# A change to a kernel

A Trainium2 kernel in raw Bass. Each change is traced through the code before it is run; then its result is given, and at the end why.

## The inputs

From the reference program:

~~~python
D_MODEL = 1024
BATCH = 1
SEQ = 1024
DEPTH = 1
DEC_BATCH = 8
DEC_SEQ = 4
PAST_LEN = 1024
PAGE_SIZE = 128
PLE_DIM = 256
GROUP_W = D_MODEL // 4
CONV_W = 3
POOL_WINDOWS = (2, 4, 8, 16)
POOL_GW = GROUP_W // len(POOL_WINDOWS)
POOL_BUF = max(POOL_WINDOWS) - 1
DSA_HEADS = 4
DSA_HD = GROUP_W // DSA_HEADS
IDX_HEADS = 8
IDX_HD = 64
IDX_SCALE = IDX_HEADS ** -0.5 * IDX_HD ** -0.5
TOPK_MAX = 256
DIFF_HEADS = 4
DIFF_VD = GROUP_W // DIFF_HEADS
DIFF_QD = DIFF_VD // 2
D_FF = 2816
Q_BLOCK = 128
EPS = 1e-6
SPLIT_SIZES = (GROUP_W, GROUP_W, GROUP_W,
               GROUP_W,
               DSA_HEADS * DSA_HD, DSA_HD, DSA_HD,
               IDX_HEADS * IDX_HD, IDX_HEADS, IDX_HD,
               DIFF_HEADS * 2 * DIFF_QD, DIFF_HEADS * 2 * DIFF_QD, DIFF_HEADS * DIFF_VD)
D_IN = sum(SPLIT_SIZES)
kernel_name = 'hymba_style_hybrid_decode_step'
~~~

The reference program's inputs, by name, type and shape:

~~~text
x_prompt: float32 [1, 1024, 1024]
x_sample: float32 [8, 4, 1024]
state_conv_a: float32 [1, 8, 2, 256]
state_pool: float32 [1, 8, 15, 256]
state_ffn: float32 [1, 8, 2, 2816]
cache_c_k: float32 [80, 1, 128, 64]
cache_c_v: float32 [80, 1, 128, 64]
cache_c_idx: float32 [80, 1, 128, 64]
cache_d_k: float32 [80, 1, 128, 4, 64]
cache_d_v: float32 [80, 1, 128, 4, 64]
page_table: int32 [8, 8]
p_prompt: float32 [1, 1, 1024, 256]
p_sample: float32 [1, 8, 4, 256]
norm_mix: float32 [1, 1024]
w_in: float32 [1, 1024, 2760]
conv_a: float32 [1, 3, 256]
pool_maps: float32 [1, 4, 64, 64]
pool_scale: float32 [1, 256]
diff_lambda: float32 [1, 4, 32]
diff_subln: float32 [1, 64]
w_out: float32 [1, 1024, 1024]
norm_ffn: float32 [1, 1024]
w_gate: float32 [1, 1024, 2816]
w_up: float32 [1, 1024, 2816]
conv_ffn: float32 [1, 3, 2816]
w_down: float32 [1, 2816, 1024]
norm_ple: float32 [1, 1024]
w_ple_gate: float32 [1, 1024, 1024]
w_ple: float32 [1, 256, 1024]
norm_final: float32 [1024]
~~~

## The kernel

This version passes the check below. Parts that the changes do not touch are left out, as marked.

~~~python
import math
from contextlib import ExitStack
import numpy as np
import concourse.bass as bass
from concourse import mybir
P = 128
D = 1024
KC = D // P
SEQ, DB, DT = 1024, 8, 4
NS = DB * DT
NT = SEQ + NS
QT = SEQ // P
# ... lines 13 to 27 left out
TA = 3
NA = TA * P
NB = NT - NA
# ... lines 31 to 43 left out
TILES = list(range(TA, QT))
# ... lines 45 to 73 left out
PARAM, PARAM_N = layout([("g_mix", KC), ("g_ffn", KC), ("g_ple", KC), ("g_final", KC), ("conv_a", 6),
                         ("pool_scale", 2), ("conv_ffn", FC * 3), ("subln", 1)])
def ff_block(kind, f, half=0):
# ... lines 77 to 80 left out
QUANTA = [("pa", n, 0, 24, n) for n in range(NZ)]
# ... lines 82 to 90 left out
    for kind in ("g", "u"):
# ... lines 92 to 119 left out
NQ = len(QUANTA)
# ... lines 121 to 125 left out
for kind in PROMPT:
    ITEMS += [(kind, i, h) for i in range(TA) for h in range(4)]
# ... lines 128 to 148 left out
UNITS = [(i, a, min(512, (i + 1) * P - a), p) for i in [TA - 1] + TILES for a in range(0, (i + 1) * P, 512) for p in range(4)]
# ... lines 150 to 159 left out
TILE_UNITS = {i: 1 + max(u for u in range(NU) if UNITS[u][0] == i) for i in [TA - 1] + TILES}
# ... lines 161 to 203 left out
for n in range(NZ, NQ):
    kind, f, c = QUANTA[n][:3]
    last = limit(n + 2)
    if kind in ("pb", "out", "d"):
# ... lines 208 to 245 left out
A_STAGE_AT = stage_places(A_STAGES, 3, ITEMS.index(("dsa", TA - 1, 0)), (1, 2))
B_STAGE_AT = stage_places(B_STAGES, SIDX_STEP + 1, DSA_B, (1, 2, 3))
MISC_AT = {0: [("v", t) for t in range(TA)], 3: [("maps", 0, 0), ("maps", 1, 0)]}
# ... lines 249 to 251 left out
for t in range(TA, QT + 1):
    MISC_AT.setdefault(V_STEP + t - TA, []).append(("v", t))
# ... lines 254 to 256 left out
WCOL_STEP = V_STEP + QT - TA + 1
# ... lines 258 to 278 left out
    kind, i, h = ITEMS[n]
# ... lines 280 to 295 left out
def build(nc, d):
# ... lines 297 to 299 left out
    with ExitStack() as ctx:
# ... lines 301 to 304 left out
        AT_H = 0
        AT_XA = AT_H + KC * NT
# ... lines 307 to 309 left out
        AT_TN = AT_W + 6 * KC * P
# ... lines 311 to 320 left out
        H = at("H", [P, KC, NT], AT_H)
        xh_a, xl_a = at("xh_a", [P, KC, NA], AT_XA, f32r), at("xl_a", [P, KC, NA], AT_XA + KC * NA, f32r)
# ... lines 323 to 329 left out
        TN_a, TN_b = at("TN_a", [P, 3, NA], AT_TN), at("TN_b", [P, 3, NB], AT_TN)
# ... lines 331 to 392 left out
        ps8 = ctx.enter_context(nc.psum_tensor("ps", [P, 8, 512], f32))
# ... lines 394 to 403 left out
        def bank(j):
            return ps8[:, j]
# ... lines 406 to 408 left out
        part_a, part_b = slice(0, NA), slice(NA, NT)
        class Chain:
# ... lines 411 to 427 left out
            def until(self, mark):
                self.eng.wait_ge(self.sem, mark)
# ... lines 430 to 435 left out
        dense_mm = sem("dense_products")
# ... lines 437 to 453 left out
        class Norm:
            def __init__(self, signals, turn, src, gain, rows, sums, factors, split=None, out=None):
# ... lines 456 to 460 left out
                self.sq, self.sum, self.stat, self.std, self.diag, self.bcast, self.xn, self.hi, self.lo, self.rec = signals
            def until(self, eng, signal, value):
                unsplit = KC * (self.signals is first_norms and self.turn > 1 and signal in (self.hi, self.lo))
                each = {self.sq: KC, self.sum: KC - 1, self.xn: KC, self.hi: KC, self.lo: KC}.get(signal, 1)
                eng.wait_ge(signal, self.turn * each + value - unsplit)
            def tiles(self):
                return [(t, P if t < self.full else self.rest) for t in range(self.full + (self.rest > 0))]
            def square(self, act, k):
                if k >= 3:
                    self.until(act, self.sum, k - 2)
                nc.scalar.activation(self.rows[0 if k == 0 else 1 + k % 2], self.src(k), ACT.Square).then_inc(self.sq, 1)
            def add(self, dve, k):
                self.until(dve, self.sq, k + 1)
                if k > 1:
                    self.until(dve, self.sum, k - 1)
                nc.vector.tensor_tensor(self.rows[0], self.rows[0], self.rows[1 + k % 2], ALU.add).then_inc(self.sum, 1)
            def pe_sums(self, pe):
                self.until(pe, self.sum, KC - 1)
# ... lines 479 to 481 left out
            def act_stat(self, act):
                self.until(act, self.stat, 1)
# ... lines 484 to 488 left out
            def pool(self, pool):
                self.until(pool, self.std, 1)
# ... lines 491 to 494 left out
            def dve_diag(self, dve):
                self.until(dve, self.rec, 1)
# ... lines 497 to 503 left out
            def pe_bcast(self, pe):
                self.until(pe, self.diag, 1)
                for t, w in self.tiles():
                    rhs = self.rows[0][:, t * P:(t + 1) * P] if t < self.full else diag_s[:, :]
                    last = nc.tensor.matmul(self.factors[:, t * P:t * P + w], ones[0:w, :], rhs, start=True, stop=True)
                last.then_inc(self.bcast, 1)
            def dve_scale(self, dve, k):
                if k == 0:
                    self.until(dve, self.bcast, 1)
                if k >= 2 and not self.out:
                    self.until(dve, self.lo, k - 1)
                nc.vector.scalar_tensor_tensor(self.out[k] if self.out else self.rows[1 + k % 2], self.src(k), self.gain[:, k:k + 1], self.factors,
                                               ALU.mult, ALU.mult).then_inc(self.xn, 1)
            def act_hi(self, act, k):
                self.until(act, self.xn, k + 1)
                nc.scalar.activation(self.split[0][:, k], self.rows[1 + k % 2], ACT.Copy).then_inc(self.hi, 1)
            def dve_lo(self, dve, k):
                self.until(dve, self.hi, k + 1)
                nc.vector.tensor_tensor(self.split[1][:, k], self.rows[1 + k % 2], self.split[0][:, k].bitcast(f32),
                                        ALU.subtract).then_inc(self.lo, 1)
            def dve_split(self, dve, first, last):
                for k in range(first, last):
                    self.dve_scale(dve, k)
                    if k:
                        self.dve_lo(dve, k - 1)
                if last == KC:
                    self.dve_lo(dve, KC - 1)
        def norm_signals(name):
            return [sem(f"{name}_{what}") for what in ("squares", "sums", "stat", "std", "diag", "bcast", "scaled", "hi", "lo", "rec")]
        first_norms, second_norms = norm_signals("norm0"), norm_signals("norm1")
        tn = lambda a: [a[:, r] for r in range(3)]
        two = lambda a, n: ps8[:, a:a + n].rearrange("p a b -> p (a b)")
        norm_a = Norm(first_norms, 0, lambda k: H[:, k, part_a], "g_mix", tn(TN_a), bank(0), bank(1)[:, 0:NA], (xh_a, xl_a))
        norm_b = Norm(second_norms, 0, lambda k: H[:, k, part_b], "g_mix", [Z[:, QI + r, part_b] for r in range(3)], bank(2),
                      two(4, 2)[:, 0:NB], (xh_b, xl_b))
        norm_ffn_a = Norm(first_norms, 1, lambda k: H[:, k, part_a], "g_ffn", tn(TN_a), bank(7), bank(6)[:, 0:NA], (xh_a, xl_a))
        norm_ffn_b = Norm(second_norms, 1, lambda k: H[:, k, part_b], "g_ffn", tn(TN_b), bank(2), two(6, 2)[:, 0:NB], (xh_b, xl_b))
        norm_ple_a = Norm(first_norms, 2, lambda k: H[:, k, part_a], "g_ple", tn(TR_a), bank(3), bank(3)[:, 0:NA], (xh_a, xl_a))
        norm_ple_b = Norm(first_norms, 3, lambda k: H[:, k, part_b], "g_ple", tn(TN_b), bank(2), two(6, 2)[:, 0:NB], (xh_b, xl_b))
        norm_final_a = Norm(second_norms, 2, lambda k: H[:, k, part_a], "g_final", tn(YR_a), bank(2), bank(3)[:, 0:NA], out=[Y_out_a[:, k] for k in range(KC)])
        norm_final_b = Norm(second_norms, 3, lambda k: H[:, k, part_b], "g_final", tn(TN_b), bank(2), two(6, 2)[:, 0:NB],
                            out=[Y_out_b[:, k] for k in range(KC)])
        conv_done, pool_done = sem("convolved"), sem("pooled")
        idx_mm, idx_relu, idx_acc = sem("idx_product"), sem("idx_relu"), sem("idx_sum")
        lam_sum, lam_exp = sem("lambda_sums"), sem("lambda_exps")
        qk_mm, row_max, neg_max = sem("logits_product"), sem("logits_masked"), sem("negated_maxima")
        exp_done, combined = sem("exponentials"), sem("maps_combined")
        tr_mm, use_cp, pv_mm = sem("transposed"), sem("transposes_copied"), sem("values_product")
        ss_ready, head_rstd, yt_ready, o_read = sem("head_squares"), sem("head_rstd"), sem("tile_output"), sem("tile_read")
        k_in, dk_in, dv_in = [sem("idx_pages_even"), sem("idx_pages_odd")], sem("diff_keys"), sem("diff_values")
        c_in = [sem("dsa_pages0"), sem("dsa_pages1")]
        zeroed, copied, wsel_set = sem("sample_zeroed"), sem("sample_copied"), sem("wsel_set")
        qis_copied = sem("idx_samples_copied")
        sidx_mm, sidx_relu, sscore_mm, sscored = sem("sidx_product"), sem("sidx_relu"), sem("sscore_product"), sem("sample_scored")
        dsq, drstd, dy = sem("dhead_squares"), sem("dhead_rstd"), sem("dhead_out")
        sc_saved, ssc_saved = (sem("scores_saved"), 16 * len(TILES)), (sem("sample_scores_saved"), 16)
        sc_back, ssc_back = (sem("scores_back"), 16 * len(TILES)), (sem("sample_scores_back"), 16)
        y_hi_a, y_lo_a, x_again_a, h_out_a = sem("mixer_hi_a"), sem("mixer_lo_a"), sem("x_again_a"), sem("residual_mixed_a")
        ag_cp, ag_conv, ag_tanh, a_mul = sem("gate_copied_a"), sem("gate_convolved_a"), sem("gate_tanh_a"), sem("gate_times_up_a")
        h_ffn_a = sem("residual_mlp_a")
        xs_hi, xs_lo, ag_hi, ag_lo = sem("mlp_input_hi_a"), sem("mlp_input_lo_a"), sem("gate_up_hi_a"), sem("gate_up_lo_a")
        def real(n):
            return sum(item[0] != "none" for item in ITEMS[:max(n, 0)])
        def maps_of(n):
            return {"none": 0, "dsa": 1}.get(ITEMS[n][0], 2)
# ... lines 569 to 582 left out
        def sample_mask(i):
            return SC[:, SC_AT[i]:SC_AT[i] + (i + 1) * P] if i in TILES else SC_a[:, :]
        SCALE = {"diff": DIFF_SCALE, "sdiff": DIFF_SCALE, "dsa": DSA_SCALE, "sdsa": DSA_SCALE}
        LAST_A_UNIT = unit(A_END)
        def split_no(s):
            return s - sum(a < s for a in SKIPPED) if type(s) is int else s - len(SKIPPED)
        def gate_up_a(f):
            slot = f % 8 if f < FSPLIT else low_slot(f)
            return gu_a[:, slot] if slot < 6 else gu_rest_a[:, slot - 6]
        def low_slot(f):
            return 4 * (down_of(f) % 2) + f % 2
        def gate_up_split(f, high):
            slot = low_slot(f) + 2 * high
            return gs_a[:, slot] if slot < 6 else gs_rest_a[:, slot - 6]
        def freed(n):
            kind, f, c = QUANTA[n][:3]
            return {"pa": (evac, f + 1), "pb": (evac, NZ + 2 * f + c + 1), "out": (h_out_a, f + 1), "g": (ag_cp, f + 1),
                    "u": (a_mul, f + 1), "d": (h_ffn_a, KC * f + c + 1)}[kind]
        def pe_quantum(pe, n, j):
            kind, f, c, count, s = QUANTA[n]
            out = bank(6 + n % 2)
            if j == 0:
                if s in SKIPPED:
                    pe.wait_ge(w_raw[s % 3], 16 * (s // 3 + 1))
                else:
# ... lines 608 to 623 stand in the diff
                cols = slice(0, NA)
                chunk_no = FSPLIT + 2 * (f - QUADS) + k
                w, x = three(t, s % 3, (gate_up_split(chunk_no, True), gate_up_split(chunk_no, False)), 4 * k + c % 4)
            elif kind in ("g", "u") and f >= FSPLIT:
                cols = slice(0, NA)
                w, x = three(t, s % 3, (xl_a[:, k], xh_a[:, k]), k)
            elif kind == "d":
                cols = slice(0, NA)
                rows = 8 // count
                w, x = wr[:, s % 3, rows * j + c % rows], gate_up_a(4 * f + j)
            elif kind in ("g", "u"):
                cols = slice(0, NA)
                w, x = wr[:, s % 3, j], x_a[:, j]
            elif kind == "pb":
                cols = slice(0, CB)
                w, x = three(t, s % 3, (xh_b[:, k, c * CB:(c + 1) * CB], xl_b[:, k, c * CB:(c + 1) * CB]), k)
            else:
                cols = slice(0, NA)
                w, x = three(t, s % 3, (xh_a[:, k], xl_a[:, k]), k)
            last = nc.tensor.matmul(out[:, cols], w, x, start=j == 0, stop=j == count - 1)
            if j == count - 1:
                last.then_inc(dense_mm, 1)
        def pe_first_projection(pe):
            for n in range(NZ):
                for j in range(24):
                    if n == 0 and j % 3 == 0:
                        norm_a.until(pe, norm_a.lo, j // 3 + 1)
# ... lines 651 to 657 stand in the diff
            for a in issue(place):
                pe_quantum(pe, *MM[a])
        def z_of(name, j):
            return {"gc": (Z, GC), "gh": (Z, GH), "gb": (H, GB), "qi": (Z, QI), "cv": (Z, CV), "dv": (Z, DV), "pv": (H, PV),
                    "dk": (Z, DK), "dq": (H, DQ), "cq": (H, CQ)}[name], j
        def act_evacuate(act, n):
            kind, f, c, count, s = QUANTA[n]
            act.wait_ge(dense_mm, n + 1)
            name, j = PROJ[f]
            cols, w = (part_a, NA) if kind == "pa" else (slice(NA + c * CB, NA + (c + 1) * CB), CB)
            src = bank(6 + n % 2)[:, 0:w]
            if name in ("cv", "dv"):
                act.wait_ge(conv_done, 2 if kind == "pa" else 4)
            if name == "ka":
                for half in range(2):
                    r = slice(HD * half, HD * half + HD)
                    nc.scalar.activation(Z[r, KC2, cols], src[0:HD], ACT.Copy)
                    last = nc.scalar.activation(Z[r, KI2, cols], src[HD:P], ACT.Copy)
            else:
                (where, slot), j = z_of(name, j)
                last = nc.scalar.activation(where[:, slot + j, cols], src, ACT.Copy)
            last.then_inc(evac, 1)
        def act_first_projection(act):
            for n in range(NZ + 1):
                if n:
                    act_evacuate(act, n - 1)
                if 3 <= n + 2 < NZ + 2:
                    hi_of(act, n + 2)
                if n < 4:
                    for k in (2 * n, 2 * n + 1):
                        act.wait_ge(xb_loaded[k // 2], 32)
# ... lines 689 to 696 stand in the diff
                if kind == "pb":
                    act_evacuate(act, n)
                if kind == "g":
                    act.wait_ge(dense_mm, n + 1)
                    if f >= 2:
                        act.wait_ge(a_mul, f - 1)
                    nc.scalar.activation(ge_a[:, f % 2, 2:2 + NA], bank(6 + n % 2)[:, 0:NA], ACT.Copy).then_inc(ag_cp, 1)
        def act_dense(act, place):
            for f in TANH_AT.get(place, ()):
                act.wait_ge(ag_conv, f + 1)
                nc.scalar.activation(ge_a[:, f % 2, 2:2 + NA], gv_a[:, f % 2, 0:NA], ACT.Tanh).then_inc(ag_tanh, 1)
            for f in GU_HI_AT.get(place, ()):
                act.wait_ge(a_mul, f + 1)
                nc.scalar.activation(gate_up_split(f, True), gate_up_a(f), ACT.Copy).then_inc(ag_hi, 1)
            for s in HI_AT.get(place, ()):
                if s == FIRST_SPLIT:
                    act.wait_ge(pv_mm, real(SDIFF[-1]) + 1)
                hi_of(act, s)
            if place == X_HI_AT:
                act.wait_ge(tr_mm, TR_OF["sot", SDIFF[-1]] + 1)
                norm_ffn_a.until(act, norm_ffn_a.xn, KC)
                for k in range(KC):
                    nc.scalar.activation(xl_a[:, k], x_a[:, k], ACT.Copy).then_inc(xs_hi, 1)
        def dve_first_projection(dve, link):
            for n in range(NZ + 1):
                if 3 <= n + 2 < NZ + 2:
                    lo_of(dve, n + 2)
                if n < 4:
                    for k in (2 * n, 2 * n + 1):
                        if k:
# ... lines 727 to 734 stand in the diff
                    dve_pool(dve, link, n - 16, False)
        def dve_free(dve, link, place):
            for n in FREE_AT.get(place, ()):
                kind, f, c = QUANTA[n][:3]
                if kind == "out":
                    if f == 0:
                        dve.wait_ge(x_again_a, 16 * KC)
                    dve.wait_ge(dense_mm, n + 1)
                    nc.vector.tensor_tensor(H[:, f, part_a], H[:, f, part_a], bank(6 + n % 2)[:, 0:NA], ALU.add).then_inc(h_out_a, 1)
                if kind == "d":
                    dve.wait_ge(dense_mm, n + 1)
                    if f:
                        dve.wait_ge(h_ffn_a, KC * (f - 1) + c + 1)
                    nc.vector.tensor_tensor(H[:, c, part_a], H[:, c, part_a], bank(6 + n % 2)[:, 0:NA], ALU.add).then_inc(h_ffn_a, 1)
            for f in MUL_AT.get(place, ()):
                if MUL_FIRST[f]:
                    dve_gate_mul(dve, link, f)
        def dve_gate_mul(dve, link, f):
            v, n = gv_a[:, f % 2, 0:NA], Q_OF["u", f, 0]
            dve.wait_ge(ag_tanh, f + 1)
            link(nc.vector.scalar_tensor_tensor(v, ge_a[:, f % 2, 2:2 + NA], 1.0, v, ALU.add, ALU.mult))
            dve.wait_ge(dense_mm, n + 1)
            if f == 0:
                dve.wait_ge(sidx_mm, 1)
            if f == 6:
                dve.wait_ge(sscore_mm, 1)
            if down_of(f) >= 2:
                dve.wait_ge(dense_mm, Q_OF["d", down_of(f) - 2, KC - 1] + 1)
            nc.vector.tensor_tensor(gate_up_a(f), v, bank(6 + n % 2)[:, 0:NA], ALU.mult).then_inc(a_mul, 1)
        def dve_dense(dve, link, place):
# ... lines 765 to 774 left out
            if place == X_LO_AT:
                dve.wait_ge(dense_mm, Q_OF["u", FSPLIT - 1, 0] + 1)
                for k in range(KC):
                    dve.wait_ge(xs_hi, k + 1)
                    nc.vector.tensor_tensor(xh_a[:, k], x_a[:, k], xl_a[:, k].bitcast(f32), ALU.subtract).then_inc(xs_lo, 1)
# ... lines 780 to 792 left out
        def dve_conv(dve, link, c, second):
            cols, w = (part_b, NBP) if second else (part_a, NA)
# ... lines 795 to 816 left out
            if second:
                nc.vector.tensor_tensor(tok(H[:, GB + c]), tok(H[:, GB + c]), Ts[:, :, 0:DT], ALU.mult)
                nc.vector.tensor_copy(ST[:, c, 0, 0:2], U[:, w:w + 2])
                nc.vector.tensor_copy(ST[:, c, 1:1 + DB, 0:2], Us[:, :, 4:6])
            nc.vector.tensor_tensor(H[:, GB + c, first:first + w], H[:, GB + c, first:first + w], T[:, 0:w], ALU.mult).then_inc(conv_done, 1)
# ... lines 822 to 824 left out
        def dve_pool(dve, link, c, second):
            cols, w = (part_b, NBP) if second else (part_a, NA)
# ... lines 827 to 833 left out
            x = H[:, PV + c, first:first + w]
            tok = samples(H[:, PV + c])
# ... lines 836 to 878 left out
        def pe_misc(pe, use):
            pe_use(pe, use)
            kind = use[0]
            if kind == "v":
                t = use[1]
                w, cols = (P, slice(t * P, t * P + P)) if t < QT else (NS, slice(SEQ, NT))
                pe.wait_ge(evac, NZ if t < TA else NZ + 2 * PROJ.index(("dv", 1)) + 2)
                for j, slot in enumerate((DV, DV + 1, CV)):
                    last = nc.tensor.transpose(bank(4)[0:w, j * P:(j + 1) * P], Z[:, slot, cols], c_("ident"))
            if kind == "maps":
# ... lines 889 to 891 left out
                cols = part_a if half == 0 else slice(NA + (half - 1) * CB, NA + half * CB)
                w = cols.stop - cols.start
                last = nc.tensor.matmul(bank(4)[:, 0:w], early_("maps")[:, c * P:(c + 1) * P], H[:, PV + c, cols], start=True, stop=True)
# ... lines 895 to 902 left out
        def act_misc(act, use):
# ... lines 904 to 910 left out
            if kind == "maps":
                c, half = use[1:]
                cols = part_a if half == 0 else slice(NA + (half - 1) * CB, NA + half * CB)
                last = nc.scalar.activation(H[:, PV + c, cols], bank(4)[:, 0:cols.stop - cols.start], ACT.Copy, scale=p_("pool_scale")[:, c:c + 1])
# ... lines 915 to 961 left out
                        last = nc.vector.tensor_scalar(dst[:, 0:plain], r[:, 0, 0:plain], weight, None, ALU.mult)
                    if diag:
                        last = nc.vector.scalar_tensor_tensor(dst[:, plain:w], r[:, 0, plain:w], weight, CM[:, SEQ - P:SEQ], ALU.mult, ALU.add)
                else:
                    last = nc.vector.scalar_tensor_tensor(dst, r[:, h], weight, dst, ALU.mult, ALU.add)
                if h == 0:
                    link(last)
            last.then_inc(idx_acc, 1)
        COLS = [(0, 512), (512, 512), (1024, NS)]
        def sidx_out(g, j, rows, w):
            return bank(2 * g + j)[rows, 0:w] if j < 2 else bank(5)[rows, 64 * g:64 * g + w]
        def act_idx_samples(act):
            act.wait_ge(evac, NZ + 2 * PROJ.index(("qi", 3)) + 2)
            for par in range(2):
                for h in range(IDXH):
                    half = slice(HD * (h % 2), HD * (h % 2) + HD)
                    last = nc.scalar.activation(qis[HD * par:HD * par + HD, :, 4 * h:4 * h + 4], samples(Z[half, QI + h // 2])[:, par:DB:2], ACT.Copy)
            last.then_inc(qis_copied, 1)
        def dve_wsel(dve, link):
            dve.wait_ge(use_cp, USE_OF[("wcol",)] + 1)
            for g in range(2):
                link(nc.vector.tensor_tensor_reduce(out=small[:, 20:28], in0=wcp[:, 8 * g:8 * g + 8], in1=early_("hsel"), scale=1.0,
                                                    scalar=0.0, op0=ALU.mult, op1=ALU.add, accum_out=wcol[:, g:g + 1]))
                nc.vector.tensor_scalar(wsel[:, g], early_(f"sel{g}"), wcol[:, g:g + 1], None, ALU.mult).then_inc(wsel_set, 1)
        def pe_sidx(pe):
            for odd in range(2):
                pe.wait_ge(k_in[odd], 16 * NPG * DB // 2)
            pe.wait_ge(qis_copied, 1)
            pe.wait_ge(idx_relu, NU)
            pe.wait_ge(wsel_set, 2)
            for j, (a, w) in enumerate(COLS):
                for b in range(DB):
                    half = slice(HD * (b % 2), HD * (b % 2) + HD)
                    keys = kring[half, b // 2].rearrange("p g c -> p (g c)")[:, a:a + w] if j < 2 else Z[half, KI2, SEQ:NT]
                    r = 32 * (b % 4)
                    last = nc.tensor.matmul(sidx_out(b // 4, j, slice(r, r + 32), w), qis[half, b // 2], keys, start=True, stop=True)
            last.then_inc(sidx_mm, 1)
        def act_sidx(act):
            act.wait_ge(sidx_mm, 1)
            for g in range(2):
                for j, (a, w) in enumerate(COLS):
                    last = nc.scalar.activation(srelu[:, g, a:a + w], sidx_out(g, j, slice(0, P), w), ACT.Relu, scale=IDX_SCALE)
                last.then_inc(sidx_relu, 1)
        def pe_sscore(pe):
            pe.wait_ge(sidx_relu, 2)
            for j, (a, w) in enumerate(COLS):
                out = bank(j)[0:NS, 0:w] if j < 2 else bank(5)[0:NS, 128:128 + w]
                for g in range(2):
                    last = nc.tensor.matmul(out, wsel[:, g], srelu[:, g, a:a + w], start=g == 0, stop=g == 1)
            last.then_inc(sscore_mm, 1)
        def dve_sscore(dve):
            dve.wait_ge(sscore_mm, 1)
            for j, (a, w) in enumerate(COLS[:2]):
                nc.vector.tensor_copy(SC[0:NS, SC_S + a:SC_S + a + w], bank(j)[0:NS, 0:w])
            nc.vector.tensor_tensor(SC[0:NS, SC_S + PAST:SC_N], bank(5)[0:NS, 128:128 + NS], c_("newmask", NS), ALU.add).then_inc(sscored, 1)
        CNT, POS, SGN, KK, THI, CAND, GE, TLO, NEED, TMAG, THR, RANK, NBIAS = range(13)
# ... lines 1018 to 1186 left out
        def pe_logits(pe, n):
# ... lines 1188 to 1197 left out
            if kind in PROMPT:
                S = (i + 1) * P
                for a in range(0, S, 512):
                    w = min(512, S - a)
                    for m in range(2):
# ... lines 1203 to 1207 left out
                        last = nc.tensor.matmul(flat(u + m)[:, a:a + w], H[part, q, i * P:(i + 1) * P], Z[part, k, a:a + w],
# ... lines 1209 to 1236 left out
        def pe_outputs(pe, n):
# ... lines 1238 to 1242 left out
            if kind in PROMPT:
                tile = tile_no(n)
                if h == 0 and tile:
                    pe.wait_ge(o_read, tile)
# ... lines 1247 to 1282 left out
            else:
                for g in range(NPG + 1):
                    w = P if g < NPG else NS
                    last = nc.tensor.transpose(bank(4)[0:w, g * 32:g * 32 + 32], logits(n)[0:32, g * P:g * P + w], c_("ident", 32)[:, 0:32])
            last.then_inc(tr_mm, 1)
        def pe_sample_back(pe, n):
            pe_use(pe, ("sot", n))
            for c in range(2):
                last = nc.tensor.transpose(bank(4)[:, 64 * c:64 * c + 64], so_rows[0:64, c * P:(c + 1) * P], c_("ident", 64)[:, 0:64])
            last.then_inc(tr_mm, 1)
        def pe_tile(pe, n):
            if ends_tile(n):
                pe.wait_ge(yt_ready, tile_no(n) + 1)
                pe_use(pe, ("y", n))
                for j in range(2):
                    last = nc.tensor.transpose(bank(4)[:, j * P:(j + 1) * P], yt[:, j * P:(j + 1) * P], c_("ident"))
                last.then_inc(tr_mm, 1)
        def pe_mixers(pe, place):
            n, p = divmod(place, 4)
            for u in UNITS_AT.get(place, ()):
                pe_idx_unit(pe, u)
            if n == SIDX_STEP and p == 0:
                pe_sidx(pe)
            if n == SIDX_STEP and p == 2:
                pe_sscore(pe)
            if place == NORM_AT - 1:
                norm_ffn_a.pe_sums(pe)
            if place == NORM_AT + 2:
                norm_ffn_a.pe_bcast(pe)
            if p == 0:
                pe_logits(pe, n)
            if p == 1:
                if n >= 2:
                    pe_outputs(pe, n - 2)
                pe_tile(pe, n - 4)
            if p == 2:
                for use in MISC_AT.get(n, ()):
                    pe_misc(pe, use)
                if n:
                    pe_transposes(pe, n - 1, 0)
            if p == 3 and n:
                pe_transposes(pe, n - 1, 1)
                if n >= 2 and ITEMS[n - 2][0] == "sdiff":
                    pe_sample_back(pe, n - 2)
        def act_exp(act, n):
            kind, i, h = ITEMS[n]
            if kind == "none":
                return
            act.wait_ge(neg_max, real(n) + 1)
            prompt = kind in PROMPT
            rows, S = (P, (i + 1) * P) if prompt else (sample_rows(kind), NK)
            for m in range(maps_of(n) if prompt else 1):
                col = 2 * (n % 2) + m
                p = logits(n, m)[0:rows, 0:S]
                last = nc.scalar.activation(p, p, ACT.Exp, bias=nm[0:rows, col:col + 1], scale=SCALE[kind], accum_out=sm[0:rows, col:col + 1])
            last.then_inc(exp_done, 1)
        def act_sample(act, n):
# ... lines 1340 to 1345 left out
            else:
                o = bank(4)[0:HD, 0:32].rearrange("p (b h t) -> p h b t", b=2, h=4)
                for h in range(4):
                    half = slice(HD * (h % 2), HD * (h % 2) + HD)
                    last = nc.scalar.activation(samples(H[half, CQ + h // 2])[:, 2 * i:2 * i + 2], o[:, h], ACT.Copy)
# ... lines 1351 to 1356 left out
        def act_tile(act, n):
# ... lines 1358 to 1361 left out
            for j in range(2):
                dst = H[:, (DQ if kind == "diff" else CQ) + j, i * P:(i + 1) * P]
# ... lines 1364 to 1385 left out
        def act_sample_copies(act):
            act.wait_ge(zeroed, 1)
            for h in range(4):
                half = slice(HD * (h % 2), HD * (h % 2) + HD)
                for par in range(2):
                    last = nc.scalar.activation(qcz[HD * par:HD * par + HD, :, par * 16 + h * 4:par * 16 + h * 4 + 4],
                                                samples(H[half, CQ + h // 2])[:, par:DB:2], ACT.Copy)
            last.then_inc(copied, 1)
            for c in range(2):
                for r in range(4):
                    part = slice(32 * r, 32 * r + 32)
                    at = 16 * c + 4 * r
                    last = nc.scalar.activation(qdz[part, c, :, at:at + 4], samples(H[part, DQ + c]), ACT.Copy)
            last.then_inc(copied, 1)
        def act_mix_a(act):
# ... lines 1401 to 1404 left out
            for k in range(KC):
                nc.scalar.activation(xh_a[:, k], H[:, k, part_a], ACT.Copy).then_inc(y_hi_a, 1)
        def dve_mix_a(dve):
            for k in range(KC):
                dve.wait_ge(y_hi_a, k + 1)
                nc.vector.tensor_tensor(xl_a[:, k], H[:, k, part_a], xh_a[:, k].bitcast(f32), ALU.subtract).then_inc(y_lo_a, 1)
# ... lines 1411 to 1413 left out
        def act_mixers(act, place):
# ... lines 1415 to 1446 left out
            for m in range(KC):
                if place == sq_place(m):
                    act.wait_ge(h_out_a, m + 1)
                    norm_ffn_a.square(act, m)
            if place == NORM_AT:
                norm_ffn_a.act_stat(act)
        def dve_maxima(dve, link, n):
# ... lines 1454 to 1461 left out
            for m in range(maps_of(n)):
# ... lines 1463 to 1465 left out
                if kind in PROMPT:
                    S = (i + 1) * P
                    mask = causal(i) if kind == "diff" or i < TA - 1 else sample_mask(i)
# ... lines 1469 to 1508 left out
        def dve_tile(dve, link, n):
# ... lines 1510 to 1522 left out
            if kind == "diff":
                nc.vector.tensor_tensor(heads(ot[:, :]), o, inverse, ALU.mult).then_inc(o_read, 1)
                dve.wait_ge(o_read, tile + 1)
# ... lines 1526 to 1531 left out
            else:
                nc.vector.tensor_tensor(heads(ot[:, :]), o, inverse, ALU.mult).then_inc(o_read, 1)
                dve.wait_ge(o_read, tile + 1)
                nc.vector.tensor_copy(yt[:, :], ot[:, :]).then_inc(yt_ready, 1)
        def dve_sdiff_sum(dve, chain):
# ... lines 1537 to 1544 left out
            chain.until(added)
# ... lines 1546 to 1549 left out
        def dve_sdiff_out(dve):
            dve.wait_ge(drstd, 1)
            for c in range(2):
                nc.vector.scalar_tensor_tensor(H[:, DQ + c, SEQ:NT], od[:, 32 * c:32 * c + 32], subln[:, :],
                                               orstd[:, 32 * c:32 * c + 32], ALU.mult, ALU.mult).then_inc(dy, 1)
        SDIFF_OUT = SDIFF_TAIL + 8
        def dve_mixers(dve, chain, place):
# ... lines 1557 to 1591 left out
            for m in range(1, KC):
                if place == sq_place(m) + 1:
                    norm_ffn_a.add(dve, m)
            if place == NORM_AT + 1:
                norm_ffn_a.dve_diag(dve)
            if place in (NORM_AT + 3, NORM_AT + 4):
                k = 4 * (place - NORM_AT - 3)
                for k in range(k, k + 4):
                    if k == 0:
                        norm_ffn_a.until(dve, norm_ffn_a.bcast, 1)
                    nc.vector.scalar_tensor_tensor(x_a[:, k], norm_ffn_a.src(k), norm_ffn_a.gain[:, k:k + 1], norm_ffn_a.factors,
                                                   ALU.mult, ALU.mult).then_inc(norm_ffn_a.xn, 1)
# ... lines 1604 to 1610 left out
        def pool_mixers(pool, place):
# ... lines 1612 to 1619 left out
            if place == 4 * MIX_STEP + 2:
                for k in range(KC):
                    pool.wait_ge(y_lo_a, k + 1)
                    pool.dma_start(H[:, k, part_a], d["xT"][k, :, part_a]).then_inc(x_again_a, 16)
# ... lines 1624 to 1631 left out
            if place == NORM_AT:
                norm_ffn_a.pool(pool)
# ... lines 1634 to 1645 left out
        def idx_page(eng, b, g):
            if b < 2 and g == 0:
                eng.wait_ge(pt_in, 16)
                eng.wait_ge(dense_mm, 3 * NZ)
# ... lines 1650 to 1660 left out
        def pool_diff_values(pool, j, b, g):
            if (j, b, g) == (0, 0, 0):
                pool.wait_ge(dense_mm, Q_OF["out", KC - 1, 0] + 1)
# ... lines 1664 to 1684 left out
        def sp_second_part(sp):
# ... lines 1686 to 1688 left out
            for place in range(NPOS):
                if place == 0:
                    sp.wait_ge(dense_mm, NZ)
# ... lines 1692 to 1695 left out
                for s in at.get(place, ()):
                    sp.wait_ge(dense_mm, LAST_Q[s - 3] + 1)
# ... lines 1698 to 1707 left out
            for first, block in ((PG, W_PG), (PL, W_PLE), (GA, W_PG), (FB, W_FF), (PA, W_PLE), (OB, W_OUT)):
                if n >= first:
                    return block + n - first
        y_hi_b, y_lo_b = sem("mixer_hi_b"), sem("mixer_lo_b")
        x_again_b = [sem(f"x_again_b{k}") for k in range(2)]
        h_out = sem("residual_mixed_b")
        st_loaded, st_stored, mix_stored = sem("ffn_state_loaded"), sem("ffn_state_stored"), sem("mixer_state_stored")
        w_conv, g_cp, g_conv, g_silu = sem("conv_weights_copied"), sem("gate_copied"), sem("gate_convolved"), sem("gate_silu")
        act_mul, b_hi, b_lo = sem("gate_times_up"), sem("mlp_hi"), sem("mlp_lo")
        d_mm, h_ffn = sem("down_product"), sem("residual_mlp")
        pa_in, pb_in, p_hi, p_lo = sem("ple_loaded_a"), sem("ple_loaded_b"), sem("ple_hi"), sem("ple_lo")
        ple_mm, ple_cp = sem("ple_product"), sem("ple_copied")
        ga_mm, s_gate_a, h_ple_a = sem("ple_gate_product_a"), sem("ple_gate_a"), sem("residual_ple_a")
        s_gate, h_ple = sem("ple_gate_b"), sem("residual_ple_b")
        y_rows = sem("y_rows")
        def product_b(pe, first_bank, slot, ready=None):
            order = [(k, c) for k in range(KC) for c in range(2)] if ready else [(k, c) for c in range(2) for k in range(KC)]
            for k, c in order:
                if ready and c == 0:
                    ready(k)
                cols = slice(c * CB, (c + 1) * CB)
                for t in range(3):
                    w, x = three(t, slot, (xh_b[:, k, cols], xl_b[:, k, cols]), k)
                    last = nc.tensor.matmul(bank(first_bank + c)[:, 0:CB], w, x, start=k == 0 and t == 0, stop=k == KC - 1 and t == 2)
            return last
# ... lines 1733 to 1744 stand in the diff
                pe.wait_ge(w_lo, split_no(OB + m) + 1)
                if m >= 2:
                    pe.wait_ge(h_out, m - 1)
# ... lines 1748 to 1755 stand in the diff
            norm_ffn_b.pe_bcast(pe)
        def norm_rows(pe, first, last):
            for m in range(first, last):
                pe_ple_a(pe, m)
        def pe_ple_a(pe, m):
            n = PA + m // 4
            if m == 0:
                pe.wait_ge(p_lo, 2)
                pe.wait_ge(h_out, KC)
            if m % 4 == 0:
                pe.wait_ge(w_lo, split_no(n) + 1)
            if m >= 2:
                pe.wait_ge(ple_cp, m - 1)
            for q in range(2):
                for t in range(3):
                    w, x = three(t, n % 3, (ph_a[:, q], pl_a[:, q]), 4 * q + m % 4)
                    last = nc.tensor.matmul(bank(4 + m % 2)[:, 0:NA], w, x, start=q == 0 and t == 0, stop=q == 1 and t == 2)
            last.then_inc(ple_mm, 1)
        def act_out(act):
            for m in range(KC):
                act.wait_ge(w_used, m + 1)
                hi_of(act, OB + m + 2)
                if m:
                    act.wait_ge(h_out, m)
                    norm_ffn_b.square(act, m - 1)
                if m < 4:
                    if m == 0:
                        act.wait_ge(h_ffn_a, KC * DOWNS)
                    norm_ple_a.square(act, 2 * m)
                    norm_ple_a.square(act, 2 * m + 1)
                if m == 5:
                    norm_ple_a.act_stat(act)
# ... lines 1788 to 1795 left out
            norm_ple_a.until(act, norm_ple_a.diag, 1)
# ... lines 1797 to 1801 left out
            for k in range(KC):
                norm_ffn_b.act_hi(act, k)
# ... lines 1804 to 1812 left out
        def dve_out(dve):
            for m in range(KC):
                dve.wait_ge(w_used, m + 1)
                dve.wait_ge(x_again_b[m // 4], 64)
                h = two_chunks(H[:, m, part_b])
# ... lines 1818 to 1821 left out
                if m < 4:
                    for k in (2 * m, 2 * m + 1):
                        if k:
                            norm_ple_a.add(dve, k)
# ... lines 1826 to 1829 left out
                if m == 6:
                    norm_ple_a.dve_diag(dve)
# ... lines 1832 to 1834 left out
            norm_ffn_b.dve_split(dve, 0, KC)
# ... lines 1836 to 1867 left out
        def first_rows(pe, k):
            if k in (2, 4):
                pe_ple_a(pe, 5 + k // 2)
            norm_ffn_b.until(pe, norm_ffn_b.lo, k + 1)
        V = 2 * KC
        def pe_down(pe, g, s):
            pe.wait_ge(b_lo, 2 * g + 2)
            if s == 0:
                norm_ple_a.until(pe, norm_ple_a.xn, KC)
# ... lines 1877 to 1891 left out
        def act_gate_up(act, g, s):
            for q in range(2):
# ... lines 1894 to 1907 left out
                if s < 2 and type(g) is int and g == s:
                    for k in (4 * s + 2 * q, 4 * s + 2 * q + 1):
                        norm_ple_a.act_hi(act, k)
# ... lines 1911 to 1920 left out
        def dve_gate_up(dve, chain, g, s):
            link = chain.link
            for q in range(2):
# ... lines 1924 to 1938 left out
                if s < 2 and type(g) is int and g == s:
                    norm_ple_a.dve_split(dve, 4 * s + 2 * q, 4 * s + 2 * q + 2)
# ... lines 1941 to 1954 left out
        def dve_down(dve, g, s):
            for m in range(KC):
# ... lines 1957 to 1960 left out
                for c in range(2):
# ... lines 1962 to 1965 left out
                    cols = H[:, m, NA + c * CB:NA + (c + 1) * CB]
# ... lines 1967 to 1988 left out
        def sp_last_part(sp):
            for n in range(OB, OB + 3):
                sp.wait_ge(dense_mm, LAST_Q[n - 3] + 1)
# ... lines 1992 to 2022 left out
            for k in range(KC):
                norm_final_a.until(sp, norm_final_a.xn, k + 1)
                sp.dma_start(d["y"][k, :, part_a], Y_out_a[:, k]).then_inc(y_rows, 16)
        def pool_ple_a(pool):
            for k in range(2):
                pool.dma_start(praw_a[:, k], d["pT"][k, :, part_a]).then_inc(pa_in, 16)
        def pool_ple_b(pool):
            norm_ple_a.until(pool, norm_ple_a.lo, KC)
# ... lines 2031 to 2036 left out
        def pe_gate_a(pe, m):
            n = GA + m
            pe.wait_ge(w_lo, split_no(n) + 1)
            if m == 0:
                norm_ple_a.until(pe, norm_ple_a.lo, KC)
            if m >= 2:
                pe.wait_ge(s_gate_a, m - 1)
            for k in range(KC):
                for t in range(3):
                    w, x = three(t, n % 3, (xh_a[:, k], xl_a[:, k]), k)
                    last = nc.tensor.matmul(bank(m % 2)[:, 0:NA], w, x, start=k == 0 and t == 0, stop=k == KC - 1 and t == 2)
            last.then_inc(ga_mm, 1)
        def pe_ple_b(pe):
            pe.wait_ge(p_lo, 4)
            norm_ple_b.until(pe, norm_ple_b.std, 1)
# ... lines 2052 to 2065 left out
        def pe_tail(pe):
            for m in range(KC):
# ... lines 2068 to 2070 left out
                if m == 3:
                    norm_ple_b.pe_bcast(pe)
            pe_ple_b(pe)
            for m in range(KC):
# ... lines 2075 to 2078 left out
                if m == 0:
                    norm_ple_b.until(pe, norm_ple_b.lo, KC)
# ... lines 2081 to 2086 left out
                if m == 2:
                    norm_final_a.pe_bcast(pe)
            norm_final_a.until(pe, norm_final_a.xn, KC)
            norm_final_b.pe_sums(pe)
            norm_final_b.pe_bcast(pe)
# ... lines 2092 to 2099 left out
        def act_tail(act):
            for m in range(KC):
# ... lines 2102 to 2107 left out
                if 3 <= m < 7:
                    norm_ple_b.act_hi(act, m - 3)
# ... lines 2110 to 2113 left out
            for m in range(KC):
# ... lines 2115 to 2120 left out
                if m < 4:
                    norm_ple_b.act_hi(act, m + 4)
                if m % 4 == 3:
                    hi_of(act, PL + m // 4 + 2)
            for m in range(KC):
# ... lines 2126 to 2132 left out
                if m == 1:
                    norm_ple_b.until(act, norm_ple_b.diag, 1)
# ... lines 2135 to 2140 left out
            norm_final_a.until(act, norm_final_a.diag, 1)
            norm_final_b.act_stat(act)
        def dve_gate_a(dve, link, m):
# ... lines 2144 to 2146 left out
            nc.vector.tensor_tensor(H[:, m, part_a], H[:, m, part_a], SG_a[:, m % 2], ALU.add).then_inc(h_ple_a, 1)
        def dve_tail(dve, link):
            for m in range(KC):
# ... lines 2150 to 2154 left out
                if m >= 3:
                    norm_ple_b.dve_split(dve, m - 3, m - 2)
# ... lines 2157 to 2160 left out
            for m in range(KC):
                if m:
                    norm_final_a.add(dve, m)
                if m < 3:
                    norm_ple_b.dve_split(dve, m + 5, m + 6)
                if m % 4 == 3:
                    lo_of(dve, PL + m // 4 + 2)
            for m in range(KC):
# ... lines 2169 to 2172 left out
                nc.vector.tensor_tensor(H[:, m, part_b], H[:, m, part_b], SG_b[:, m % 2], ALU.add).then_inc(h_ple, 1)
# ... lines 2174 to 2184 left out
        def sp_store(sp):
            for k in range(KC):
                norm_final_b.until(sp, norm_final_b.xn, k + 1)
# ... lines 2188 to 2190 left out
        def _(sp):
            for k in range(KC):
                sp.dma_start(H[:, k, part_a], d["xT"][k, :, part_a]).then_inc(x_loaded[k // 2], 16)
            for n in range(3):
                load_block(sp, n, n)
            for k in range(KC):
                sp.dma_start(H[:, k, part_b], d["xT"][k, :, part_b]).then_inc(xb_loaded[k // 2], 16)
            for n in range(3, NZ + 3):
                sp.wait_ge(dense_mm, n - 2)
# ... lines 2200 to 2205 left out
        def _(pool):
# ... lines 2207 to 2216 left out
            norm_b.pool(pool)
            for place in range(NPOS):
                pool_mixers(pool, place)
            for k in range(KC):
                pool.wait_ge(y_lo_b, k + 1)
                pool.dma_start(H[:, k, part_b], d["xT"][k, :, part_b]).then_inc(x_again_b[k // 4], 16)
            pool_ple_a(pool)
            norm_ple_a.pool(pool)
# ... lines 2225 to 2233 left out
        def _(act):
# ... lines 2235 to 2241 left out
            for k in range(KC):
                norm_a.act_hi(act, k)
# ... lines 2244 to 2255 left out
        def _(dve):
# ... lines 2257 to 2270 left out
            norm_a.dve_split(dve, 0, KC)
# ... lines 2272 to 2284 left out
        def _(pe):
            pe.wait_ge(ones_set, 1)
            norm_a.pe_sums(pe)
            norm_a.pe_bcast(pe)
# ... lines 2289 to 2320 left out
def constants():
# ... lines 2322 to 2342 left out
    tiles = [TA - 1] + TILES
# ... lines 2344 to 2373 left out
def parameters(i):
# ... lines 2375 to 2379 left out
    put("g_ffn", i["norm_ffn"][0].reshape(KC, P).T)
# ... lines 2381 to 2438 left out
~~~

## The check

Each version is built for the chip and then run in the instruction-level simulator with its race detector on. The run must end, and the outputs must be finite and agree with the reference within bounds. A version can fail by a data race, a semaphore race, a deadlock, NaN or inf, wrong values, a read of memory that it has not written, or a refusal by the build. The simulator fills memory that was never written with NaN and refuses most reads of bytes that still belong to an earlier tile. The race detector takes semaphore waits and drains, with what follows from them, as order. Queue order serves between TensorE's matmuls and transposes, except in the row-tile case below; on another engine it does not order a compute instruction's write after an earlier compute instruction's read, whatever the distance. It also counts as data races, when nothing orders them, two engines on one PSUM bank and 32-partition quadrant, reads included; two matmuls from different row tiles of one tiling mode into one bank and quadrant; and two Pool instructions in which different Q7 cores both read or both write the same 16 partitions, the cores being counted from each operand's start partition. A wait on an engine's compute instruction covers its earlier compute instructions. Most reads of SBUF or PSUM bytes last written under another tensor's name are refused, padding included.

## Change 1, to the kernel above

~~~diff
--- before.py
+++ after.py
@@ -608,16 +608,17 @@
                     pe.wait_ge(w_lo, split_no(s) + 1)
                 if n >= 2:
                     pe.wait_ge(*freed(n - 2))
-                if (kind, f) == ("out", 0):
-                    pe.wait_ge(y_lo_a, KC)
                 if (kind, f) == ("g", 0):
                     pe.wait_ge(h_out_a, KC)
-                    norm_ffn_a.until(pe, norm_ffn_a.xn, KC)
                 if kind == "d" and f < QUADS:
                     pe.wait_ge(a_mul, 4 * f + count)
                 elif kind == "d":
                     pe.wait_ge(ag_lo, 2 * (f - QUADS) + 2)
             k, t = j // 3, j % 3
+            if (kind, f) == ("out", 0) and t == 0:
+                pe.wait_ge(y_lo_a, k + 1)
+            if (kind, f) == ("g", 0):
+                norm_ffn_a.until(pe, norm_ffn_a.xn, j + 1)
             if (kind, f) == ("g", FSPLIT) and t == 0:
                 pe.wait_ge(xs_lo, k + 1)
             if kind == "d" and f >= QUADS:
@@ -651,7 +652,7 @@
                     pe_quantum(pe, n, j)
                 if n == 7:
                     norm_b.pe_sums(pe)
-                if n == 9:
+                if n == 10:
                     norm_b.pe_bcast(pe)
             norm_b.until(pe, norm_b.lo, KC)
         def pe_dense(pe, place):
@@ -689,8 +690,8 @@
                         norm_b.square(act, k)
                 if n == 8:
                     norm_b.act_stat(act)
-                if 10 <= n < 18:
-                    norm_b.act_hi(act, n - 10)
+                if 11 <= n < 19:
+                    norm_b.act_hi(act, n - 11)
         def act_free(act, place):
             for n in FREE_AT.get(place, ()):
                 kind, f, c = QUANTA[n][:3]
@@ -727,8 +728,8 @@
                             norm_b.add(dve, k)
                 if n == 9:
                     norm_b.dve_diag(dve)
-                if 10 <= n < 18:
-                    norm_b.dve_split(dve, n - 10, n - 9)
+                if 11 <= n < 19:
+                    norm_b.dve_split(dve, n - 11, n - 10)
                 if n in (3, 6):
                     dve_conv(dve, link, n // 3 - 1, False)
                 if n in (16, 17):
@@ -1733,12 +1734,13 @@
         def act_mix_b(act):
             act.wait_ge(dy, 2)
             act.wait_ge(use_cp, len(USES))
-            act.wait_ge(dense_mm, NQ)
             for k in range(KC):
                 nc.scalar.activation(xh_b[:, k], H[:, k, part_b], ACT.Copy).then_inc(y_hi_b, 1)
         def dve_mix_b(dve):
             for k in range(KC):
                 dve.wait_ge(y_hi_b, k + 1)
+                if k == 2:
+                    dve.wait_ge(dense_mm, NQ)
                 nc.vector.tensor_tensor(xl_b[:, k], H[:, k, part_b], xh_b[:, k].bitcast(f32), ALU.subtract).then_inc(y_lo_b, 1)
         def pe_out(pe):
             for m in range(KC):
@@ -1748,8 +1750,7 @@
                 product_b(pe, 4 * (m % 2), (OB + m) % 3, None if m else lambda k: pe.wait_ge(y_lo_b, k + 1)).then_inc(w_used, 1)
                 if m == 4:
                     norm_ple_a.pe_sums(pe)
-                if m == 6:
-                    norm_ple_a.pe_bcast(pe)
+            norm_ple_a.pe_bcast(pe)
             norm_rows(pe, 0, 3)
             norm_ffn_b.pe_sums(pe)
             norm_rows(pe, 3, 6)
~~~

### Trace

1. The hunks, in order.
- `pe_quantum`, first `out` block: `y_lo_a >= KC` at j = 0 becomes `y_lo_a >= k + 1` at each t = 0. It touches `xh_a`, `xl_a` and `bank(6 + n % 2)`.
- `pe_quantum`, first `g` block: `xn >= KC` at j = 0 becomes `xn >= j + 1` at each j. It touches `x_a`, `norm_ffn_a`'s signals and `bank(6 + n % 2)`.
- `pe_first_projection`: `norm_b.pe_bcast` moves from n = 9 to n = 10 (banks 4 and 5).
- The ACT and DVE first-projection loops: `norm_b`'s `act_hi` and `dve_split` move from n = 10..17 to 11..18.
- `act_mix_b` loses `dense_mm >= NQ`; `dve_mix_b` gains it at k = 2 (`xh_b`, `xl_b`).
- `pe_out`: `norm_ple_a.pe_bcast` moves from m = 6 to after the loop (bank 3).

2. The `out` block. Does each product find its operands? The count is 24: j = 0 waits `y_lo_a >= 1`, j = 12 waits for 5, j = 21 waits for 8. `three` is given `(xh_a[:, k], xl_a[:, k])`. DVE writes `xl_a[:, k]` after `dve.wait_ge(y_hi_a, k + 1)`, so count k + 1 covers ACT's `xh_a[:, k]` too. `dense_mm` rises only at j = 23, after the wait for 8. The output bank is guarded by `pe.wait_ge(*freed(n - 2))` at j = 0. Neither side of `dve_mix_a`, as printed, depends on this product, so no cycle appears. Closed.

3. The `g` block, counting. `w, x = wr[:, s % 3, j], x_a[:, j]` uses j as the chunk, so j runs 0..7. `until` with turn 1 and `xn` gives 8 + j + 1: 9, then 13 at j = 4, then 16 at j = 7. The `unsplit` correction needs turn > 1, so it is 0. `norm_a` supplied 8 in turn 0. DVE increments `xn` once per `x_a[:, k]`. The operand read is therefore ordered chunk by chunk, and the values of the counts are right.

4. The `g` block, its output. What else did the old wait for all eight protect? The declaration is `norm_ffn_a = Norm(first_norms, 1, ..., tn(TN_a), bank(7), bank(6)[:, 0:NA], ...)`. The factors sit in bank 6, all 128 partitions, columns 0..383. At `NORM_AT + 3` and `NORM_AT + 4` DVE runs `scalar_tensor_tensor(x_a[:, k], norm_ffn_a.src(k), ..., norm_ffn_a.factors, ...)` for k = 0..7, so bank 6 is read until the eighth `xn`.

The product's bank is `bank(6 + n % 2)`, which needs n for `("g", 0, 0)`. The `pa` quanta number NZ. `freed` numbers `pb` as `NZ + 2 * f + c + 1`, two per f, which makes 2·NZ, and `idx_page` waits `dense_mm >= 3 * NZ` for all of them. There are KC = 8 `out` quanta, as `freed` and `h_out_a >= KC` show. The first `g` needs all eight residuals, and `for kind in ("g", "u")` puts g first. So n = 3·NZ + 8, with the parity of NZ.

5. NZ by hand from the split sizes: four groups of 256 give 8 blocks (gb, gc, gh, pv). The DSA query gives 2 (cq). The DSA key 64 and index key 64 share `ka`: 1. The DSA value 64 with the 8 index weights is `cv`: 1. Index queries 512 give 4 (`qi`, whose last index is 3). dq, dk and dv give 2 each: 6. The sum is 8 + 2 + 1 + 1 + 4 + 6 = 22. It agrees with the names in `z_of` plus `ka`, and with `n in (16, 17)` and a split ending at n = 18, all inside NZ. Then n = 66 + 8 = 74, even, and the output is bank 6. The builder of `QUANTA` is partly left out, but the printed numbering leaves no room for another kind before this one.

6. The interleaving. After the broadcast DVE finishes k = 0, and `xn` reaches 9. PE's j = 0 passes and issues `matmul(bank(6)[:, 0:384], ..., start=True)`. DVE is then at k = 1, reading bank 6. The two engines meet on one bank and all four quadrants, at the same bytes. The Trainium skill's PSUM page says that the chip does not arbitrate this and that the guard must go by bank and quadrant. Beyond the collision, the product overwrites the reciprocal factors that k = 1..7 still need.

7. Does another wait close it? At j = 0 PE waits for the weights, for `freed(72)`, which is `(h_out_a, 7)`, and for `h_out_a >= 8`. All of these precede the norm's scaling or are unrelated to it. `xn >= 16` comes only at j = 7, after seven matmuls have written the bank. The one remaining guard would be a mixer wait on PE, issued between `NORM_AT + 2` and this quantum, that covers the last scale. The places of the quanta (`issue`, `MM`) and several mixer waits are left out, so that cannot be excluded. No printed line in this path supplies it.

8. The `norm_b` shift. PE broadcasts after quantum 10, which needs evac 9, made by ACT at its n = 9. `dve_diag` is at DVE n = 9, before the new `dve_split(0, 1)` at n = 11, which waits for `bcast`. ACT's `act_hi` for 0 at n = 11 waits for that scaling. The trips are k = 0 at n = 11, k = 4 at 15 and k = 7 at 18, where `last == KC` adds the final low part. The loops reach n = 22, so all eight fit. PE still ends with `norm_b.until(pe, norm_b.lo, KC)`. No cycle is found.

9. The mix. ACT may now write `xh_b` before the dense work ends. The named readers of `xh_b` are the `pb` quanta, long finished: `idx_relu`, the mixers and `use_cp >= len(USES)` come after them. DVE's `xl_b[:, 0]` and `xl_b[:, 1]` also go early, and from k = 2 the old wait stands. Whether `xh_b` or those two chunks share bytes with `gu_a` or `gs_a` is decided by address lines left out. PE finishes `dense_mm` without needing `y_lo_b`, so the new wait cannot form a cycle in the printed lines.

10. The broadcast of `norm_ple_a`. Its sums and factors are both in bank 3, while `product_b` uses banks 0, 1, 4 and 5. `dve_diag` at m = 6 precedes it, and `norm_rows` follows. ACT waits there for `diag`, not `bcast`, after its loop. The later broadcast holds up nothing that the loop needs. Closed.

11. Weighing. The chief fault is steps 4 to 7: the first gate product is released by one scaled chunk into bank 6 while DVE still reads its factors from bank 6. The detector should name it before values are compared, although overwritten factors would also give wrong values. The residue of doubt is an unseen PE wait that happens to cover all eight scalings, and, less likely, an overlap behind step 9. The forecast is a data race on PSUM bank 6.

Verdict before the run: it fails with a data race (chance of passing: 15 in 100).

### Result

The version failed with a data race.

~~~text
PsumBankConflict: PSUM bank conflict (core 0): PE WRITE(ps) and the earlier DVE READ(ps) both use PSUM bank 6, partitions 0-31, and nothing orders them: the earlier instruction is DVE instruction #636 and engine PE is only synchronized with DVE instructions through #633.
Prior Instruction I-8305 : DVE TensorScalarPtr out=[dt.float32@x_a_52_set+1152:[[3072, 128], [1, 384]]] in=[dt.float32@H_49_set+3168:[[8448, 128], [1, 384]], dt.float32@par_set+11:[[107, 128], [1, 1]], dt.float32@ps_set+3072:[[4096, 128], [1, 384]]] op0=AluOpType.mult reverse0=False op1=AluOpType.mult reverse1=False apply_transpose=False is_tensor_scalar_addr=False is_scalar_tensor_tensor=True is_tensor_tensor_scan=False negate_second_output=False  update:S[norm0_scaled]++1
Current Instruction I-13896 :  PE Matmult wait:S[norm0_scaled]>=9 out=[dt.float32@ps_set+3072:[[4096, 128], [1, 384]]] in=[dt.float32@x_a_52_set:[[3072, 128], [1, 384]], dt.float32@wr_58_set+1024:[[3072, 128], [1, 128]]] start_tensor_calc=True stop_tensor_calc=False tile_size=(128, 128) tile_position=(0, 0) 
~~~

## Trying a fix

Steps 4 to 7 found this fault. PE's Matmult, released by `norm0_scaled >= 9`, writes bank 6 with DVE covered through #633 only; #636 scales chunk 3 (offset 1152 = 3 * 384). The factors need bank 7, as the next product there, quantum 75, follows the wait for 16.

~~~diff
--- before.py
+++ after.py
@@ -537,5 +537,5 @@
         norm_b = Norm(second_norms, 0, lambda k: H[:, k, part_b], "g_mix", [Z[:, QI + r, part_b] for r in range(3)], bank(2),
                       two(4, 2)[:, 0:NB], (xh_b, xl_b))
-        norm_ffn_a = Norm(first_norms, 1, lambda k: H[:, k, part_a], "g_ffn", tn(TN_a), bank(7), bank(6)[:, 0:NA], (xh_a, xl_a))
+        norm_ffn_a = Norm(first_norms, 1, lambda k: H[:, k, part_a], "g_ffn", tn(TN_a), bank(7), bank(7)[:, 0:NA], (xh_a, xl_a))
         norm_ffn_b = Norm(second_norms, 1, lambda k: H[:, k, part_b], "g_ffn", tn(TN_b), bank(2), two(6, 2)[:, 0:NB], (xh_b, xl_b))
         norm_ple_a = Norm(first_norms, 2, lambda k: H[:, k, part_a], "g_ple", tn(TR_a), bank(3), bank(3)[:, 0:NA], (xh_a, xl_a))
~~~

Gate product 74 now writes bank 6 while DVE reads factors in bank 7. The broadcast may replace the sums there: `diag` follows `rec`, `std` and the statistic's read, as in `norm_ple_a`, which shares bank 3. Quantum 75 writes bank 7 only after the gate's j = 7 waited for all eight scalings. No count changes. The remaining risk is a hidden overlap of `xh_b` or the first two `xl_b` chunks with dense operands, now written earlier. Chance of passing: 77 in 100.

The patched version passed the check.

The pass confirms that the shared bank was the fault; the patched version was not run on a chip. The patch cures it with no added wait, keeps the per-chunk start and gives up nothing of the change. "The factors need bank 7" is too strong: a wait for all eight scalings at j = 0 also orders bank 6, at that start's cost. That ACT's read of the sums precedes `diag` rests partly on left-out lines.

## Why change 1 failed

The old `norm_ffn_a.until(pe, norm_ffn_a.xn, KC)` at j = 0 guarded both the operands and the output bank, which then held the factors for all eight scalings.

The deciding rule, from the Trainium skill's PSUM page and the check, is that two engines need order per bank and quadrant. That page says the chip raises `PSUM_COLLISION` and colliding reads mostly return wrong data; the matmul also overwrites factors still needed, so a chip would be harmed if the accesses meet (not run).

The trace in hindsight. Steps 4 to 7 decided it. The message confirms n even and shows that no left-out wait orders k = 3, settling step 7's doubt.

Step 9 is false in "The named readers of `xh_b` are the `pb` quanta": `product_b` reads `xh_b` as well, though in `pe_out` only after `y_lo_b`. Its address doubt rested on left-out lines; the patched version keeps those early `xh_b` and `xl_b` writes and passed in the simulator, which is not a run on a chip.

To carry over. When a wait for a whole stage is split into per-chunk waits, check whether the old wait also kept the consumer's output bank, in the quadrants that it writes, clear of accesses that the stage's later chunks still make on another engine, as here the reads of the factors.
